# A change to a kernel

A Trainium2 kernel in Tile for eight cores. Each change is traced through the code before it is run; then its result is given, and at the end why.

## The inputs

From the reference program:

~~~python
D_MODEL = 1024
BATCH = 1
SEQ = 1024
DEPTH = 1
MEM_LEN = 256
SB_HEADS = 8
SB_HEAD_DIM = D_MODEL // 16
SB_WIDTH = SB_HEADS * SB_HEAD_DIM
SB_BLOCK = 128
RET_HEADS = 4
RET_QK_DIM = D_MODEL // 8
RET_V_DIM = 2 * RET_QK_DIM
RET_QK_WIDTH = RET_HEADS * RET_QK_DIM
RET_V_WIDTH = RET_HEADS * RET_V_DIM
RET_CHUNK = 128
ROPE_BASE = 10000.0
N_BRANCHES = 2
OFF_SB_Q = 0
OFF_SB_K = OFF_SB_Q + SB_WIDTH
OFF_SB_V = OFF_SB_K + SB_WIDTH
OFF_RET_Q = OFF_SB_V + SB_WIDTH
OFF_RET_K = OFF_RET_Q + RET_QK_WIDTH
OFF_RET_V = OFF_RET_K + RET_QK_WIDTH
OFF_RET_G = OFF_RET_V + RET_V_WIDTH
OFF_GATE = OFF_RET_G + RET_V_WIDTH
IN_WIDTH = OFF_GATE + N_BRANCHES * D_MODEL
MEM_HEADS = 4
MEM_HEAD_DIM = D_MODEL // MEM_HEADS
FFN_HIDDEN = -(-8 * D_MODEL // (3 * 256)) * 256
DN_ALPHA = (2.0 * DEPTH) ** 0.25
DN_BETA = (8.0 * DEPTH) ** -0.25
LN_EPS = 1e-5
kernel_name = "hybrid_stickbreak_retention_deepnorm"
_drawn_inputs = setup_float32
def setup_float32(seed: int = 0) -> dict:
    key = jax.random.key(0)
    ks = jax.random.split(key, 24)
    nrm = lambda k, shape: jax.random.normal(k, shape, jnp.float32)
    def dense(k, fan_in, fan_out, scale=1.0):
        return nrm(k, (DEPTH, fan_in, fan_out)) * (fan_in ** -0.5) * scale
    gain = lambda k: 1.0 + 0.02 * nrm(k, (DEPTH, D_MODEL))
    bias = lambda k, n: 0.02 * nrm(k, (DEPTH, n))
    col_scale = jnp.concatenate([
        jnp.ones((OFF_SB_V,), jnp.float32),
        jnp.full((SB_WIDTH,), DN_BETA, jnp.float32),
        jnp.ones((2 * RET_QK_WIDTH,), jnp.float32),
        jnp.full((RET_V_WIDTH,), DN_BETA, jnp.float32),
        jnp.ones((RET_V_WIDTH + N_BRANCHES * D_MODEL,), jnp.float32)])
    mem_kv_scale = jnp.concatenate([jnp.ones((D_MODEL,), jnp.float32),
                                    jnp.full((D_MODEL,), DN_BETA, jnp.float32)])
    return {
        "x": nrm(ks[0], (BATCH, SEQ, D_MODEL)),
        "mem": nrm(ks[1], (BATCH, MEM_LEN, D_MODEL)),
        "w_in": dense(ks[2], D_MODEL, IN_WIDTH) * col_scale,
        "b_gate": bias(ks[3], N_BRANCHES * D_MODEL),
        "w_sb_o": dense(ks[4], SB_WIDTH, D_MODEL),
        "w_ret_o": dense(ks[5], RET_V_WIDTH, D_MODEL),
        "w_mix_o": dense(ks[6], D_MODEL, D_MODEL, DN_BETA),
        "ln1_g": gain(ks[7]),
        "ln1_b": bias(ks[8], D_MODEL),
        "w_mem_q": dense(ks[9], D_MODEL, D_MODEL),
        "w_mem_kv": dense(ks[10], D_MODEL, 2 * D_MODEL) * mem_kv_scale,
        "w_mem_o": dense(ks[11], D_MODEL, D_MODEL, DN_BETA),
        "ln2_g": gain(ks[12]),
        "ln2_b": bias(ks[13], D_MODEL),
        "w_ffn_in": dense(ks[14], D_MODEL, 2 * FFN_HIDDEN, DN_BETA),
        "w_ffn_out": dense(ks[15], FFN_HIDDEN, D_MODEL, DN_BETA),
        "ln3_g": gain(ks[16]),
        "ln3_b": bias(ks[17], D_MODEL),
    }
def setup_float32(seed=0):
    import zlib
    import numpy as np
    out = dict(_drawn_inputs(seed))
    spreads = {}
    factors = {'b_gate': 38.346,
     'ln1_g': 7.769,
     'ln1_b': 8.092,
     'ln2_g': 7.929,
     'ln2_b': 7.542,
     'ln3_g': 8.162,
     'ln3_b': 8.212}
    for name, (base, spread) in spreads.items():
        noise = np.random.default_rng([zlib.crc32(name.encode()), seed]).standard_normal(out[name].shape)
        drawn = base * np.exp(spread * noise) if base else spread * noise
        out[name] = __import__('jax').numpy.asarray(drawn.astype(out[name].dtype))
    for name, factor in factors.items():
        out[name] = (out[name] * factor).astype(out[name].dtype)
    return out
def setup_inputs():
    return {k: jnp.asarray(v).astype(jnp.bfloat16) for k, v in setup_float32(0).items()}
~~~

## The kernel

This version passes the check below.

~~~python
import math
import ml_dtypes
import numpy as np
import concourse.bass as bass
from concourse import mybir
from concourse.libnrt import PhysicalAddress, get_dma_mask_from_physical, logical_to_physical_core_id
BF = mybir.dt.bfloat16
F32 = mybir.dt.float32
ACT = mybir.ActivationFunctionType
ALU = mybir.AluOpType
AX = mybir.AxisListType
ALPHA = 2.0 ** 0.25
EPS = 1e-5
GROUPS = [list(range(8))]
def input_shard_spec():
    return {}
def _chip(arm):
    base = arm.logical - arm.logical % 8
    return arm.logical % 8, [logical_to_physical_core_id(base + r, arm.node_id_4, trn_type="TRN2") for r in range(8)]
def _engines(src, dsts, per):
    free, got = 0xFFFF, {}
    for d in sorted(dsts, key=lambda d: bin(get_dma_mask_from_physical(src, d)).count("1")):
        ok = [e for e in range(16) if (free & get_dma_mask_from_physical(src, d)) >> e & 1][:per]
        assert len(ok) == per
        got[d] = sum(1 << e for e in ok)
        free &= ~got[d]
    return got
def _send_all(tc, cc, sem, pieces_of):
    for arm in tc.SwitchCoreId([mybir.EngineType.Pool]):
        rank, phys = _chip(arm)
        masks = _engines(phys[rank], phys, 2)
        transfers = []
        for r in range(8):
            pa = PhysicalAddress.from_phys(phys[r])
            transfers.append(bass.RemoteDMATransfer(
                dma_engine_mask=masks[phys[r]],
                pieces=[([a], [bass.Dst(b, rid=pa.rid, pnc=pa.pnc, write_sem=sem.sem)]) for a, b in pieces_of(rank, r)],
            ))
        cc.remote_dma_fused(transfers)
def _send_qk(tc, cc, sem, src, dst):
    for arm in tc.SwitchCoreId([mybir.EngineType.Pool]):
        rank, phys = _chip(arm)
        to = [phys[rank], phys[rank ^ 1]]
        masks = _engines(phys[rank], to, 8)
        cc.remote_dma_fused([bass.RemoteDMATransfer(
            dma_engine_mask=masks[d],
            pieces=[([src], [bass.Dst(dst[:, rank % 2, :], rid=PhysicalAddress.from_phys(d).rid, pnc=PhysicalAddress.from_phys(d).pnc, write_sem=sem.sem)])]) for d in to])
    cc.wait_inc(sem, 16, acquire=[dst[:]])
def _send_pair(tc, cc, sem, pieces):
    for arm in tc.SwitchCoreId([mybir.EngineType.Pool]):
        rank, phys = _chip(arm)
        peer = phys[rank ^ 1]
        pa = PhysicalAddress.from_phys(peer)
        cc.remote_dma_fused([bass.RemoteDMATransfer(
            dma_engine_mask=_engines(phys[rank], [peer], 8)[peer],
            pieces=[([a], [bass.Dst(b, rid=pa.rid, pnc=pa.pnc, write_sem=sem.sem)]) for a, b in pieces])])
    cc.wait_inc(sem, 8, acquire=[b for _, b in pieces])
def _consts():
    bf = ml_dtypes.bfloat16
    i = np.arange(128)
    ident = np.eye(128, dtype=np.float32)
    maskneg = np.where(i[None, :] >= i[:, None], -1e30, 0.0)
    mask01 = (i[None, :] >= i[:, None]).astype(np.float32)
    ones = np.ones((128, 128), np.float32)
    misc = np.concatenate([ident, maskneg, ones / 1024, ones / 256, ], 1).astype(bf)
    half = 64
    inv = (1.0 / (np.float32(10000.0) ** (np.arange(half, dtype=np.float32) / np.float32(half)))).astype(np.float32)
    ang = (np.arange(1024, dtype=np.float32)[:, None] * inv[None, :]).astype(np.float32)
    cos = np.cos(ang).T
    sin = np.sin(ang).T
    rope = np.concatenate([np.concatenate([cos, cos], 0), np.concatenate([sin, -sin], 0)], 1).astype(bf)
    lg = np.log1p(-np.exp2(-5.0 - np.arange(4, dtype=np.float64)))
    pos = np.arange(1024, dtype=np.float64)
    ksc = np.exp(lg[:, None] * (512.0 - pos)[None, :]) * (128.0 ** -0.5)
    ksc = ksc.reshape(4, 8, 128).transpose(0, 2, 1).astype(np.float32)
    isc = np.exp(lg[:, None] * (pos - 512.0)[None, :]).astype(bf)
    dec = np.where(mask01 > 0, np.exp(lg[:, None, None] * (i[None, None, :] - i[None, :, None])), 0.0) * (128.0 ** -0.5)
    return misc, rope, ksc, isc, dec.astype(np.float32)
def kernel(tc, ins, outs):
    nc = tc.nc
    out = outs[0]
    misc_np, rope_np, ksc_np, isc_np, dec_np = _consts()
    misc_d = nc.inline_tensor(misc_np, name="c_misc")
    rope_d = nc.inline_tensor(rope_np, name="c_rope")
    ksc_d = nc.inline_tensor(ksc_np, name="c_ksc")
    isc_d = nc.inline_tensor(isc_np, name="c_isc")
    dec_d = nc.inline_tensor(dec_np, name="c_dec")
    PE, AC = mybir.EngineType.PE, mybir.EngineType.Activation
    x = ins["x"][0]
    mem = ins["mem"][0]
    w_in = ins["w_in"][0]
    kt = lambda w: w.rearrange("(k p) c -> p k c", p=128)
    w_in_k = kt(w_in)
    pid = nc.sync.partition_id()
    head2 = pid // 2
    half = pid % 2
    tl = tc.sbuf_pool(name="tl", bufs=1)
    ra = tc.sbuf_pool(name="ringA", bufs=10)
    pp = tc.psum_pool(name="ps", bufs=1)
    with tl as tl, ra as ringA, pp as psp, tc.manual_schedule(engines={PE, AC, mybir.EngineType.SP, mybir.EngineType.Pool}):
        def ps(shape, dt=F32, tag="g", bufs=4):
            return psp.tile(shape, dt, name="ps", tag=tag, bufs=bufs)
        def slot(ring):
            return ring.tile([128, 8, 512], BF, name="wr", tag="wr")
        def load_cols(ring, w_k, c0, n=512):
            t = slot(ring)
            nc.sync.dma_start(out=t[:, :, 0:n], in_=w_k[:, :, c0:c0 + n])
            return t
        def load_after(ins_, load):
            tc.add_manual_dep(load.ins, ins_.ins.name, mybir.DependencyInfo(mybir.DependencyClass.Sync, mybir.DependencyReason.DATA), reason="an exchange first")
        def copy(e, out, in_):
            return nc.scalar.copy(out, in_) if e == "A" else nc.vector.tensor_copy(out, in_)
        def transpose_rows(dst, src, e):
            p = ps([128, 8, 128], BF, "t", 2)
            for k in range(8):
                nc.tensor.transpose(p[:, k, :], src[:, k * 128:(k + 1) * 128], ident)
            return copy(e, dst, p[:])
        def lin1(w, src, mn=4):
            p = ps([128, 4, 128])
            for m in range(mn):
                for k in range(8):
                    nc.tensor.matmul(p[:, m, :], w[:, k, m * 128:(m + 1) * 128], src[:, k, :], start=k == 0, stop=k == 7)
            return p
        def linT(dst_fn, wch, src, kn=8):
            for hf in range(len(wch)):
                p = ps([128, 4, 128])
                for m in range(4):
                    for k in range(kn):
                        nc.tensor.matmul(p[:, m, :], wch[hf][:, k, m * 128:(m + 1) * 128], src[:, k, :], start=k == 0, stop=k == kn - 1)
                dst_fn(hf, p)
        nc.scalar.preload_act_table_set("sigmoid_and_others")
        sbT = tl.tile([128, 4, 128], BF, name="sbT")
        rtT = tl.tile([128, 8, 128], BF, name="rtT")
        kv = tl.tile([128, 8, 512], BF, name="kv")
        gate = tl.tile([128, 16, 128], BF, name="gate")
        sg = tl.tile([128, 8, 128], BF, name="sg")
        xoT = tl.tile([128, 8, 128], BF, name="xoT")
        vT = tl.tile([128, 34], F32, name="vT")
        epsc = tl.tile([128, 1], F32, name="epsc")
        nc.gpsimd.memset(epsc[:], EPS)
        epsa = tl.tile([128, 1], F32, name="epsa")
        nc.gpsimd.memset(epsa[:], EPS / ALPHA ** 2)
        ln3 = tl.tile([128, 2, 1024], BF, name="ln3")
        misc = tl.tile([128, 4, 128], BF, name="misc")
        ident, maskneg, mean1024, mean256 = (misc[:, i, :] for i in range(4))
        IA = 1.0 / ALPHA
        with tc.sbuf_pool(name="p1", bufs=1) as p1:
            wgc = [p1.tile([128, 8, 128], BF, name="wgc%d" % t) for t in range(3)]
            xT = p1.tile([128, 8, 1024], BF, name="xT")
            wsbqk = p1.tile([128, 8, 2, 64], BF, name="wsbqk")
            wvv = p1.tile([128, 8, 192], BF, name="wvv")
            wrqk = p1.tile([128, 8, 128], BF, name="wrqk")
            krow = p1.tile([128, 8, 128], BF, name="krow")
            idle = krow[:, 0:4, :].rearrange("p a b -> p (a b)")
            nc.vector.memset(idle, 0.0)
            pw = ps([128, 512])
            def warm0(n):
                for _ in range(n):
                    nc.tensor.matmul(pw[:], idle[:, 0:128], idle, start=True, stop=True)
            warm0(13)
            def xT_in(r, n):
                nc.sync.dma_start_transpose(out=xT[:, :, r:r + n], in_=x[r:r + n, :])
            xT_in(0, 256)
            for t in range(2):
                nc.sync.dma_start(out=wsbqk[:, :, t, :], in_=w_in_k[:, :, bass.ds(pid * 64 + t * 512, 64)])
            xT_in(256, 256)
            nc.sync.dma_start(out=misc[:], in_=misc_d[:, :].rearrange("p (a b) -> p a b", b=128))
            nc.sync.dma_start(out=wvv[:, :, 0:64], in_=w_in_k[:, :, bass.ds(pid * 64 + 1024, 64)])
            nc.sync.dma_start(out=wvv[:, :, 64:192], in_=w_in_k[:, :, bass.ds(pid * 128 + 2560, 128)])
            xT_in(512, 256)
            xT_in(768, 256)
            nc.sync.dma_start_transpose(out=xoT[:], in_=x[bass.ds(pid * 128, 128), :])
            mslot = slot(ringA)
            wmkv = mslot[:, 0:4, :].rearrange("p a b -> p (a b)").rearrange("p (k t c) -> p k t c", k=8, t=2)
            memT = mslot[:, 4:8, :].rearrange("p a b -> p (a b)").rearrange("p (k c) -> p k c", k=8)
            nc.sync.dma_start_transpose(out=memT, in_=mem[:, :])
            nc.sync.dma_start(out=wrqk[:], in_=w_in_k[:, :, bass.ds(head2 * 128 + half * 512 + 1536, 128)])
            rope = p1.tile([128, 2, 1024], BF, name="rope")
            nc.sync.dma_start(out=rope[:], in_=rope_d[:, :].rearrange("p (a b) -> p a b", a=2))
            isc = p1.tile([128, 1024], BF, name="isc")
            nc.sync.dma_start(out=isc[:], in_=isc_d[bass.ds(head2, 1), :].broadcast_to([128, 1024]))
            dec = p1.tile([128, 128], F32, name="dec")
            nc.sync.dma_start(out=dec[:], in_=dec_d[bass.ds(head2, 1), :, :].rearrange("o p c -> (o p) c"))
            ksc = p1.tile([128, 8], F32, name="ksc")
            nc.sync.dma_start(out=ksc[:], in_=ksc_d[bass.ds(head2, 1), :, :].rearrange("o p c -> (o p) c"))
            vecs = tl.tile([34, 128], BF, name="vecs")
            nc.sync.dma_start(out=vecs[0:2, :], in_=ins["b_gate"][0].rearrange("(t a b) -> t a b", t=2, b=128)[:, bass.ds(pid, 1), :].rearrange("t o b -> (t o) b"))
            for i, nm in enumerate(("ln1_g", "ln1_b", "ln2_g", "ln2_b")):
                nc.sync.dma_start(out=vecs[2 + i * 8:10 + i * 8, :], in_=ins[nm][0].rearrange("(a b) -> a b", b=128))
            def load_gc(t):
                return nc.sync.dma_start(out=wgc[t][:], in_=w_in_k[:, :, bass.ds(pid * 128 + 3584 + t * 1024, 128)])
            load_gc(0)
            load_gc(1)
            qT = p1.tile([128, 1024], BF, name="qT")
            kT = p1.tile([128, 1024], BF, name="kT")
            nc.gpsimd.memset(qT[64:128, :], 0.0)
            nc.gpsimd.memset(kT[64:128, :], 0.0)
            vsb = p1.tile([128, 8, 64], BF, name="vsb")
            vrt = p1.tile([128, 8, 128], BF, name="vrt")
            def QK(r, n):
                p = ps([128, 512])
                for k in range(8):
                    nc.tensor.matmul(p[:, 0:n], wsbqk[:, k, :, :], xT[:, k, r:r + n], start=k == 0, stop=k == 7)
                nc.vector.tensor_scalar(qT[0:64, r:r + n], p[0:64, 0:n], 0.125, None, ALU.mult)
                nc.scalar.copy(kT[0:64, r:r + n], p[64:128, 0:n])
            def VV(r):
                p = ps([128, 2, 256])
                for j in range(2):
                    for k in range(8):
                        nc.tensor.matmul(p[:, j, 0:192], xT[:, k, (r + j) * 128:(r + j + 1) * 128], wvv[:, k, :], start=k == 0, stop=k == 7)
                nc.vector.tensor_copy(vsb[:, r:r + 2, :], p[:, :, 0:64])
                nc.scalar.copy(vrt[:, r:r + 2, :], p[:, :, 64:192])
            send_sb = p1.tile([64, 8, 128], BF, name="send_sb")
            send_rt = p1.tile([128, 8, 128], BF, name="send_rt")
            send_g = p1.tile([128, 3, 1024], BF, name="send_g")
            send_kv = p1.tile([128, 512], BF, name="send_kv")
            send_qk = p1.tile([128, 1024], BF, name="send_qk")
            W, WT = {}, {}
            def Z(i):
                K = (i + 1) * 128
                beta = p1.tile([128, 1024], BF, name="beta", bufs=3)
                rem = p1.tile([128, 1024], F32, name="rem", bufs=3)
                for c in range(0, K, 512):
                    n = min(512, K - c)
                    last = c + n == K
                    p = ps([128, 512], F32, "z", 2)
                    nc.tensor.matmul(p[:, 0:n], qT[:, i * 128:(i + 1) * 128], kT[:, c:c + n], start=True, stop=not last)
                    if last:
                        nc.tensor.matmul(p[:, n - 128:n], ident, maskneg, start=False, stop=True)
                    nc.scalar.activation(rem[:, c:c + n], p[:, 0:n], ACT.Sigmoid, scale=-1.0)
                    nc.scalar.activation(beta[:, c:c + n], p[:, 0:n], ACT.Sigmoid)
                R = p1.tile([128, 1024], BF, name="R", bufs=3)
                nc.gpsimd.memset(R[:, K - 1:K], 1.0)
                nc.vector.tensor_tensor_scan(R[:, K - 2::-1], rem[:, K - 1:0:-1], rem[:, K - 1:0:-1], 1.0, ALU.mult, ALU.min)
                if i < 4 or i > 5:
                    nc.gpsimd.tensor_tensor(beta[:, 0:K], beta[:, 0:K], R[:, 0:K], ALU.mult)
                else:
                    nc.vector.tensor_tensor(beta[:, 0:K], beta[:, 0:K], R[:, 0:K], ALU.mult)
                W[i] = beta
            def T(i, e):
                p = ps([128, 8, 128], BF, "t", 2)
                for j in range(i + 1):
                    nc.tensor.transpose(p[:, j, :], W[i][:, j * 128:(j + 1) * 128], ident)
                wT = p1.tile([128, 8, 128], BF, name="wT", bufs=2)
                WT[i] = wT
                return copy(e, wT[:, 0:i + 1, :], p[:, 0:i + 1, :])
            def PV(i):
                po = ps([64, 128])
                for j in range(i + 1):
                    nc.tensor.matmul(po[:], vsb[:, j, :], WT[i][:, j, :], start=j == 0, stop=j == i)
                nc.vector.tensor_copy(send_sb[:, i, :], po[:])
            rqk = p1.tile([128, 2, 1024], BF, name="rqk")
            rq, rk = rqk[:, 0, :], rqk[:, 1, :]
            rqs = p1.tile([128, 1024], BF, name="rqs")
            def RP(c):
                sl = slice(c * 512, (c + 1) * 512)
                p = ps([128, 512])
                for k in range(8):
                    nc.tensor.matmul(p[:], wrqk[:, k, :], xT[:, k, sl], start=k == 0, stop=k == 7)
                raw = p1.tile([128, 512], BF, name="rraw", bufs=2)
                nc.scalar.copy(raw[:], p[:])
                ta = p1.tile([128, 512], BF, name="ra", bufs=2)
                tb = p1.tile([128, 512], BF, name="rb", bufs=2)
                nc.vector.tensor_tensor(tb[0:64, :], raw[64:128, :], rope[64:128, 1, sl], ALU.mult)
                nc.vector.tensor_tensor(tb[64:128, :], raw[0:64, :], rope[0:64, 1, sl], ALU.mult)
                nc.vector.tensor_tensor(ta[:], raw[:], rope[:, 0, sl], ALU.mult)
                return nc.vector.tensor_tensor(send_qk[:, sl], ta[:], tb[:], ALU.add)
            def RQS():
                nc.vector.tensor_tensor(rqs[:], rq, isc[:], ALU.mult)
            st = p1.tile([128, 8, 128], BF, name="st")
            state = p1.tile([128, 7, 128], BF, name="state")
            def KR():
                p = ps([128, 8, 128], BF, "t", 2)
                for j in range(7):
                    nc.tensor.transpose(p[:, j, :], rk[:, j * 128:(j + 1) * 128], ident)
                nc.vector.tensor_tensor(krow[:, 0:7, :], p[:, 0:7, :], ksc[:, 0:7].unsqueeze(2).broadcast_to([128, 7, 128]), ALU.mult)
            def SD(h):
                p = ps([128, 4, 128])
                for a in range(4):
                    n = h * 4 + a
                    nc.tensor.matmul(p[:, a, :], rk[:, n * 128:(n + 1) * 128], rq[:, n * 128:(n + 1) * 128], start=True, stop=True)
                nc.vector.tensor_tensor(st[:, h * 4:h * 4 + 4, :], p[:], dec[:].unsqueeze(1).broadcast_to([128, 4, 128]), ALU.mult)
            def SN():
                for h in range(2):
                    ns = range(4) if h == 0 else range(4, 7)
                    p = ps([128, 4, 128])
                    for n in ns:
                        for j in range(n + 1):
                            nc.tensor.matmul(p[:, n % 4, :], krow[:, j, :], vrt[:, j, :], start=j == 0, stop=j == n)
                    nc.scalar.copy(state[:, ns[0]:ns[-1] + 1, :], p[:, 0:len(ns), :])
            def RO(h):
                p = ps([128, 4, 128])
                for a in range(4):
                    n = h * 4 + a
                    nc.tensor.matmul(p[:, a, :], vrt[:, n, :], st[:, n, :], start=True, stop=n == 0)
                    if n:
                        nc.tensor.matmul(p[:, a, :], state[:, n - 1, :], rqs[:, n * 128:(n + 1) * 128], start=False, stop=True)
                return copy("AV"[h], send_rt[:, h * 4:h * 4 + 4, :], p[:])
            def MK():
                p = ps([128, 512])
                for k in range(8):
                    nc.tensor.matmul(p[:, 0:256], wmkv[:, k, 0, :], memT[:, k, :], start=k == 0, stop=k == 7)
                for m in range(2):
                    for k in range(8):
                        nc.tensor.matmul(p[:, 256 + m * 128:384 + m * 128], memT[:, k, m * 128:(m + 1) * 128], wmkv[:, k, 1, :], start=k == 0, stop=k == 7)
                return nc.vector.tensor_copy(send_kv[:], p[:])
            def VECS():
                pv = ps([128, 64], BF, "t", 2)
                nc.tensor.transpose(pv[:, 0:34], vecs[:], ident[0:34, 0:34])
                nc.vector.tensor_copy(vT[:], pv[:, 0:34])
            def GT(t):
                for c in range(2):
                    sl = slice(c * 512, (c + 1) * 512)
                    p = ps([128, 512])
                    for k in range(8):
                        nc.tensor.matmul(p[:], wgc[t][:, k, :], xT[:, k, sl], start=k == 0, stop=k == 7)
                    if t:
                        nc.scalar.activation(send_g[:, t, sl], p[:], ACT.Sigmoid, bias=vT[:, t - 1:t])
                    else:
                        e = p1.tile([128, 512], F32, name="sgt")
                        nc.scalar.activation(e[:], p[:], ACT.Sigmoid)
                        nc.vector.tensor_tensor(send_g[:, t, sl], p[:], e[:], ALU.mult)
            QK(0, 256); warm0(2); Z(0); QK(256, 256); Z(1); Z(2); VV(0); Z(3); VV(2); T(0, "V"); T(1, "A"); PV(0); QK(512, 256); T(2, "V"); PV(1); QK(768, 256)
            Z(7); RP(0); T(3, "A"); PV(2); after_qk = RP(1)
            ca = tc.collective(replica_groups=GROUPS, shared_outs=[rqk[:], kv[:], sbT[:], rtT[:], sg[:], gate[:]], sems=5)
            cc = ca.__enter__()
            token = tl.tile([1, 1], F32, name="token")
            def sent():
                return nc.gpsimd.memset(token[:], 0.0)
            rows = lambda r: slice(r * 128, (r + 1) * 128)
            _send_qk(tc, cc, cc.sems[2], send_qk[:], rqk)
            w_mkv_k = kt(ins["w_mem_kv"][0])
            for t in range(2):
                i_ = nc.sync.dma_start(out=wmkv[:, :, t, :], in_=w_mkv_k[:, :, bass.ds(pid * 128 + t * 1024, 128)])
                load_after(sent(), i_) if t == 0 else None
            load_gc(2)
            wsbo_t = slot(ringA)
            wsbo = wsbo_t[:].rearrange("p (k h) c -> p k (h c)", h=2)
            nc.sync.dma_start(out=wsbo, in_=kt(ins["w_sb_o"][0]))
            Z(6); PV(3); VV(4); Z(5); VECS(); VV(6); T(7, "A"); GT(0); PV(7); Z(4); GT(1)
            _send_all(tc, cc, cc.sems[3], lambda rank, r: [
                (send_g[:, 0, rows(r)], sg[:, rank, :]), (send_g[:, 1, rows(r)], gate[:, rank, :])])
            cc.wait_inc(cc.sems[3], 16, acquire=[sg[:], gate[:, 0:8, :]])
            wro = [slot(ringA) for i in range(2)]
            load_after(sent(), nc.sync.dma_start(out=wro[0][:], in_=kt(ins["w_ret_o"][0])[:, :, 0:512]))
            T(6, "A"); KR(); RQS(); PV(6); SD(0); T(5, "A"); SD(1); SN(); PV(5); T(4, "A"); RO(0); PV(4); RO(1)
            _send_all(tc, cc, cc.sems[1], lambda rank, r: [
                (send_rt[:, r, :], rtT[:, rank, :]),
                (send_sb[:, r, :], sbT[(rank % 2) * 64:(rank % 2) * 64 + 64, rank // 2, :])])
            cc.wait_inc(cc.sems[1], 16, acquire=[sbT[:], rtT[:]])
            load_after(sent(), nc.sync.dma_start(out=wro[1][:], in_=kt(ins["w_ret_o"][0])[:, :, 512:1024]))
            wmix = [load_cols(ringA, kt(ins["w_mix_o"][0]), 0)]
            GT(2)
            nc.scalar.preload_act_table_set("natural_log_exp_and_others")
            _send_all(tc, cc, cc.sems[4], lambda rank, r: [(send_g[:, 2, rows(r)], gate[:, 8 + rank, :])])
            cc.wait_inc(cc.sems[4], 16, acquire=[gate[:, 8:16, :]])
            wmix.append(slot(ringA))
            load_after(sent(), nc.sync.dma_start(out=wmix[1][:], in_=kt(ins["w_mix_o"][0])[:, :, 512:1024]))
            wmq = [load_cols(ringA, kt(ins["w_mem_q"][0]), i * 512) for i in range(2)]
            MK()
            _send_all(tc, cc, cc.sems[0], lambda rank, r: [(send_kv[:], kv[:, rank, :])])
            cc.wait_inc(cc.sems[0], 16, acquire=[kv[:]])
            wmo = [slot(ringA) for i in range(2)]
            for i in range(2):
                i_ = nc.sync.dma_start(out=wmo[i][:], in_=kt(ins["w_mem_o"][0])[:, :, i * 512:(i + 1) * 512])
                load_after(sent(), i_) if i == 0 else None
            ca.__exit__(None, None, None)
        with tc.sbuf_pool(name="tl2", bufs=1, reuse_waits="tile") as tl2, tc.sbuf_pool(name="ringB", bufs=7, reuse_waits="tile") as ringB:
            def a2(name):
                return tl2.tile([128, 8, 128], BF, name=name, tag="a2", bufs=6)
            def f2(name, shape):
                return tl2.tile(shape, F32, name=name, tag="f2" + str(math.prod(shape) // 65536), bufs=3)
            hT = tl2.tile([128, 2, 11, 128], BF, name="hT")
            nc.sync.dma_start(out=ln3[:, 0, :], in_=ins["ln3_g"][0].partition_broadcast(128))
            nc.sync.dma_start(out=ln3[:, 1, :], in_=ins["ln3_b"][0].partition_broadcast(128))
            w_fi_k = kt(ins["w_ffn_in"][0])
            order = [ringB] * 7 + [ringA] * 2
            wfi = []
            def load_fi(g):
                n = 256 if g < 5 else 128
                t = slot(order[g])
                wfi.append(t)
                return [nc.sync.dma_start(out=t[:, :, a * n:(a + 1) * n], in_=w_fi_k[:, :, bass.ds(half * 1408 + a * 2816 + g * 256, n)]) for a in range(2)][0]
            wfi = []
            for g in range(4):
                load_fi(g)
            def rstd_of(dst, var, eps):
                nc.scalar.activation(dst, var, ACT.Ln, bias=eps[:])
                nc.scalar.activation(dst, dst, ACT.Exp, scale=-0.5)
            def residual(src):
                p = [ps([128, 512], F32, "z", 2) for _ in range(2)]
                for k in range(8):
                    o = slice((k % 4) * 128, (k % 4 + 1) * 128)
                    nc.tensor.matmul(p[k // 4][:, o], src[:, k, :], ident, start=k % 4 == 0, stop=False, skip_group_check=True)
                return p
            px = residual(xoT)
            rt2 = a2("rt2")
            nc.vector.tensor_tensor(rt2[:], rtT[:], rtT[:], ALU.mult)
            pm = ps([128, 4, 128])
            pq = ps([128, 4, 128])
            for src, p in ((rtT, pm), (rt2, pq)):
                for h in range(4):
                    for e in range(2):
                        nc.tensor.matmul(p[:, h, :], mean256, src[:, 2 * h + e, :], start=e == 0, stop=e == 1)
            msq = f2("msq", [128, 4, 128])
            nc.scalar.activation(msq[:], pm[:], ACT.Square)
            tn = tl2.tile([128, 4, 2, 128], F32, name="tn", tag="f4", bufs=2)
            bc2 = lambda a, n=4: a.unsqueeze(2).broadcast_to([128, n, 2, 128])
            r4 = rtT[:].rearrange("p (h e) c -> p h e c", e=2)
            nc.vector.tensor_tensor(tn[:], r4, bc2(pm[:]), ALU.subtract)
            var = f2("var", [128, 4, 128])
            nc.vector.tensor_tensor(var[:], pq[:], msq[:], ALU.subtract)
            rs = f2("rs", [128, 4, 128])
            rstd_of(rs[:], var[:], epsc)
            yr = a2("yr")
            tnf = tn[:].rearrange("p h e c -> p (h e) c")
            nc.vector.tensor_tensor(tnf, tnf, sg[:], ALU.mult)
            for hf in range(2):
                nc.vector.tensor_tensor(yr[:, 4 * hf:4 * hf + 4, :].rearrange("p (h e) c -> p h e c", e=2), tn[:, 2 * hf:2 * hf + 2], bc2(rs[:, 2 * hf:2 * hf + 2, :], 2), ALU.mult)
            mi = a2("mi")
            y_sb = tl2.tile([128, 8, 128], F32, name="ysb", tag="f4", bufs=2)
            linT(lambda hf, p: nc.vector.scalar_tensor_tensor(y_sb[:, hf * 4:(hf + 1) * 4, :], p[:], IA, gate[:, hf * 4:(hf + 1) * 4, :], ALU.mult, ALU.mult), [wsbo[:, :, 0:512], wsbo[:, :, 512:1024]], sbT, kn=4)
            def ret_out(hf, p):
                t = f2("rot", [128, 4, 128])
                for q in range(2):
                    s = slice(q * 2, q * 2 + 2)
                    ss = slice(hf * 4 + q * 2, hf * 4 + q * 2 + 2)
                    nc.vector.scalar_tensor_tensor(t[:, s, :], p[:, s, :], IA, gate[:, 8 + ss.start:8 + ss.stop, :], ALU.mult, ALU.mult)
                    nc.vector.tensor_tensor(mi[:, ss, :], y_sb[:, ss, :], t[:, s, :], ALU.add)
            linT(ret_out, wro, yr)
            def warm(n):
                p = ps([128, 512])
                for _ in range(n):
                    nc.tensor.matmul(p[:], ident, misc[:, 0:4, :], start=True, stop=True)
            def rows_mm(p, wch, src, ks, cs=(0, 1), last=False):
                for k in ks:
                    for c in cs:
                        nc.tensor.matmul(p[c][:], src[:, k, :], wch[c][:, k, :], start=False, stop=last and k == ks[-1], skip_group_check=True)
            def ln_stats(p, st6):
                mv = tl2.tile([128, 2], F32, name="mv")
                nc.vector.bn_aggr(mv[:], st6[:])
                rs = tl2.tile([128, 1], F32, name="rs3")
                rstd_of(rs[:], mv[:, 1:2], epsa)
                return mv, rs
            def rows_ln(dst, p, wch, src, gi, bi):
                st6 = tl2.tile([128, 2, nc.vector.BN_STATS_DIM], F32, name="st6")
                for c in range(2):
                    rows_mm(p, wch, src, (6, 7), (c,), True)
                    nc.vector.bn_stats(st6[:, c, :], p[c][:])
                warm(4)
                mv, rs = ln_stats(p, st6)
                nmr = tl2.tile([128, 1], F32, name="nmr")
                nc.vector.scalar_tensor_tensor(nmr[:], mv[:, 0:1], -1.0, rs[:], ALU.mult, ALU.mult)
                yb = a2("yb")[:].rearrange("p a b -> p (a b)")
                nc.vector.tensor_scalar(yb[:, 0:512], p[0][:], mv[:, 0:1], rs[:, 0:1], ALU.subtract, ALU.mult)
                nc.scalar.activation(yb[:, 512:1024], p[1][:], ACT.Identity, scale=rs[:, 0:1], bias=nmr[:, 0:1])
                for c in range(2):
                    t = ps([128, 4, 128], BF, "t", 2)
                    for m in range(4):
                        nc.tensor.transpose(t[:, m, :], yb[:, (c * 4 + m) * 128:(c * 4 + m + 1) * 128], ident)
                    for m in range(4):
                        k = c * 4 + m
                        g, b = vT[:, gi + k:gi + k + 1], vT[:, bi + k:bi + k + 1]
                        if c:
                            last = nc.scalar.activation(dst[:, k, :], t[:, m, :], ACT.Identity, scale=g, bias=b)
                        else:
                            nc.vector.tensor_scalar(dst[:, k, :], t[:, m, :], g, b, ALU.mult, ALU.add)
                return last
            KORD = (0, 4, 1, 5, 2, 6, 3, 7)
            def cols_mm(banks, per, w_of, src, after):
                M = len(banks) * per
                for k in KORD[:4]:
                    for m in range(M):
                        nc.tensor.matmul(banks[m // per][:, m % per, :], w_of(m, k), src[:, k, :], start=k == 0 and m % per == 0, stop=False, skip_group_check=True)
                for m in range(M):
                    for k in KORD[4:]:
                        nc.tensor.matmul(banks[m // per][:, m % per, :], w_of(m, k), src[:, k, :], start=False, stop=k == 7, skip_group_check=True)
                    after(m)
            x1T = a2("x1T")
            rows_mm(px, wmix, mi, range(6))
            rows_ln(x1T, px, wmix, mi, 2, 10)
            mq = a2("mq")
            P = a2("P")[:].rearrange("p (a b) c -> p a (b c)", b=2)
            pT = a2("pT")[:].rearrange("p (a b) c -> p a b c", b=2)
            oT = a2("oT")
            mx = tl2.tile([128, 4], F32, name="mx")
            nmx = tl2.tile([128, 4], F32, name="nmx")
            sm = tl2.tile([128, 4], F32, name="sm")
            rc = tl2.tile([128, 4], F32, name="rc")
            def scores(h):
                p = ps([128, 256])
                for d in range(2):
                    nc.tensor.matmul(p[:], mq[:, 2 * h + d, :], kv[:, 2 * h + d, 0:256], start=d == 0, stop=d == 1)
                hs = slice(h, h + 1)
                nc.vector.reduce_max(mx[:, hs], p[:], AX.X)
                nc.vector.tensor_scalar(nmx[:, hs], mx[:, hs], -0.0625, None, ALU.mult)
                pe = f2("pe", [128, 256])
                nc.scalar.activation(pe[:], p[:], ACT.Exp, bias=nmx[:, hs], scale=0.0625, accum_out=sm[:, hs])
                nc.vector.reciprocal(rc[:, hs], sm[:, hs])
                nc.vector.tensor_scalar(P[:, h, :], pe[:], rc[:, hs], None, ALU.mult)
            def probs_t(h):
                p = ps([128, 2, 128], BF, "t", 2)
                for m in range(2):
                    nc.tensor.transpose(p[:, m, :], P[:, h, m * 128:(m + 1) * 128], ident)
                copy("AV"[h % 2], pT[:, h, :, :], p[:])
            def mem_o(h):
                p = ps([128, 2, 128])
                for e in range(2):
                    for m in range(2):
                        nc.tensor.matmul(p[:, e, :], kv[:, 2 * h + e, 256 + m * 128:384 + m * 128], pT[:, h, m, :], start=m == 0, stop=m == 1)
                if h % 2:
                    nc.scalar.activation(oT[:, 2 * h:2 * h + 2, :], p[:], ACT.Copy, scale=IA)
                else:
                    nc.vector.tensor_scalar(oT[:, 2 * h:2 * h + 2, :], p[:], IA, None, ALU.mult)
            mqp = [ps([128, 2, 128]) for _ in range(4)]
            def mq_out(m):
                if m % 2:
                    copy("AV"[m // 2 % 2], mq[:, m - 1:m + 1, :], mqp[m // 2][:])
                if m in (3, 5):
                    scores((m - 3) // 2)
            cols_mm(mqp, 2, lambda m, k: wmq[m // 4][:, k, (m % 4) * 128:(m % 4 + 1) * 128], x1T, mq_out)
            px = residual(x1T)
            scores(2)
            probs_t(0)
            scores(3)
            probs_t(1)
            mem_o(0)
            mem_o(1)
            rows_mm(px, wmo, oT, range(4))
            probs_t(2)
            probs_t(3)
            mem_o(2)
            mem_o(3)
            rows_mm(px, wmo, oT, (4, 5))
            x2T = a2("x2T")
            rows_ln(x2T, px, wmo, oT, 18, 26)
            xpT = a2("xpT")
            got = [tl2.tile([128, 512], BF, name="got%d" % c) for c in range(2)]
            evs = [slot(ringA) for _ in range(2)]
            ev = [evs[c // 2][:].rearrange("p a b -> p (a b)")[:, (c % 2) * 2048:(c % 2 + 1) * 2048].rearrange("p (r f) -> p r f", r=8) for c in range(4)]
            cx = tc.collective(replica_groups=GROUPS, shared_outs=[xpT[:], got[0][:], got[1][:], evs[0][:], evs[1][:]], sems=7)
            cc = cx.__enter__()
            _send_pair(tc, cc, cc.sems[0], [(x2T[:], xpT[:])])
            load_after(sent(), load_fi(4))
            load_fi(5)
            wfo = []
            for g in range(3):
                n = 4 if g < 2 else 3
                t = slot(order[6 + g])
                tv = t[:].rearrange("p (a h) c -> p a (h c)", h=2)
                nc.sync.dma_start(out=tv[:, 0:n, :], in_=ins["w_ffn_out"][0][bass.ds(half * 1408 + g * 512, n * 128), :].rearrange("(k p) c -> p k c", p=128))
                wfo.append(tv)
            def ffn_act(o, g, p, n=2):
                t = tl2.tile([128, 2, 128], F32, name="fsi", bufs=2)
                nc.scalar.activation(t[:, 0:n, :], p[:, 0:n, :], ACT.Silu)
                nc.vector.scalar_tensor_tensor(hT[:, o, 2 * g:2 * g + n, :], t[:, 0:n, :], IA, p[:, n:2 * n, :], ALU.mult, ALU.mult)
            nc.scalar.preload_act_table_set("silu_and_others")
            for o, src in ((0, x2T), (1, xpT)):
                pf = [ps([128, 4, 128]) for _ in range(2)]
                cols_mm(pf, 4, lambda m, k: wfi[m // 4][:, k, (m % 4) * 128:(m % 4 + 1) * 128], src, lambda m: ffn_act(o, m // 4, pf[m // 4]) if m % 4 == 3 else None)
                for g in range(2, 6):
                    ffn_act(o, g, lin1(wfi[g], src, 4 if g < 5 else 2), 2 if g < 5 else 1)
            nc.scalar.preload_act_table_set("natural_log_exp_and_others")
            py = residual(x2T)
            pp_ = [ps([128, 512]) for _ in range(2)]
            part = [tl2.tile([128, 512], BF, name="part%d" % c) for c in range(2)]
            def ffn_out(o, p, c, ks, first, last):
                for k in ks:
                    nc.tensor.matmul(p[c][:], hT[:, o, k, :], wfo[k // 4][:, k % 4, c * 512:(c + 1) * 512], start=first and k == 0, stop=last and k == ks[-1], skip_group_check=True)
            for c in range(2):
                ffn_out(1, pp_, c, range(11), True, True)
                cs = slice(c * 512, (c + 1) * 512)
                copy("VA"[c], part[c][:], pp_[c][:])
                _send_pair(tc, cc, cc.sems[1 + c], [(part[c][:], got[c][:])])
            st6 = tl2.tile([128, 4, nc.vector.BN_STATS_DIM], F32, name="st6q")
            Q = [slice(q * 256, q * 256 + 256) for q in range(4)]
            pq_ = lambda q: py[q // 2][:, Q[q % 2]]
            def out_q(q, ks):
                for k in ks:
                    nc.tensor.matmul(pq_(q), hT[:, 0, k, :], wfo[k // 4][:, k % 4, Q[q]], start=False, stop=False, skip_group_check=True)
                nc.tensor.matmul(pq_(q), ident, got[q // 2][:, Q[q % 2]], start=False, stop=True, skip_group_check=True)
            ffn_out(0, py, 0, range(11), False, False)
            ffn_out(0, py, 1, range(4), False, False)
            nc.tensor.matmul(py[0][:], ident, got[0][:], start=False, stop=True, skip_group_check=True)
            for q in range(2):
                nc.vector.bn_stats(st6[:, q, :], pq_(q))
            for q in (2, 3):
                out_q(q, range(4, 11))
                nc.vector.bn_stats(st6[:, q, :], pq_(q))
            mv, rs3 = ln_stats(py, st6)
            yo = a2("yo")[:].rearrange("p a b -> p (a b)")
            nmr = tl2.tile([128, 1], F32, name="nmr")
            yz = tl2.tile([128, 256], F32, name="yz")
            nc.vector.scalar_tensor_tensor(yz[:], pq_(0), mv[:, 0:1], ln3[:, 0, Q[0]], ALU.subtract, ALU.mult)
            nc.vector.scalar_tensor_tensor(nmr[:], mv[:, 0:1], -1.0, rs3[:], ALU.mult, ALU.mult)
            nc.vector.scalar_tensor_tensor(yo[:, Q[0]], yz[:], rs3[:, 0:1], ln3[:, 1, Q[0]], ALU.mult, ALU.add)
            for q in (1, 2, 3):
                yn = tl2.tile([128, 256], BF, name="yn", bufs=2)
                nc.scalar.activation(yn[:], pq_(q), ACT.Identity, scale=rs3[:, 0:1], bias=nmr[:, 0:1])
                nc.vector.tensor_tensor(yn[:], yn[:], ln3[:, 0, Q[q]], ALU.mult)
                nc.vector.tensor_tensor(yo[:, Q[q]], yn[:], ln3[:, 1, Q[q]], ALU.add)
            for arm in tc.SwitchCoreId([mybir.EngineType.Pool]):
                rank, phys = _chip(arm)
                if rank == 0:
                    n = sum(bin(get_dma_mask_from_physical(phys[r], phys[0])).count("1") for r in range(1, 8))
                    for c in range(4):
                        cc.wait_inc(cc.sems[3 + c], n, acquire=[ev[c]])
                else:
                    pa = PhysicalAddress.from_phys(phys[0])
                    for c in range(4):
                        cc.remote_dma_fused([bass.RemoteDMATransfer(
                            dma_engine_mask=get_dma_mask_from_physical(phys[rank], phys[0]),
                            pieces=[([yo[:, Q[c]]], [bass.Dst(ev[c][:, rank, :], rid=pa.rid, pnc=pa.pnc, write_sem=cc.sems[3 + c].sem)])])])
            cx.__exit__(None, None, None)
            with tc.If(pid == 0):
                for c in range(4):
                    nc.sync.dma_start(out=out[0].rearrange("(r p) f -> p r f", p=128)[:, 1:8, Q[c]], in_=ev[c][:, 1:8, :])
                    if c == 1:
                        nc.sync.dma_start(out=out[0, 0:128, :], in_=yo)
~~~

## The check

Each version is built for the chip and then run in the instruction-level simulator with its race detector on. The run must end, and the outputs must be finite and agree with the reference within bounds. A version can fail by a data race, a semaphore race, a deadlock, NaN or inf, wrong values, a read of memory that it has not written, or a refusal by the build. The simulator fills memory that was never written with NaN and refuses most reads of bytes that still belong to an earlier tile. Tile gives a tile its slot at its first write; tiles of one tag take their slots in the order in which the code first writes them, while other ready work may be reordered; a deadlock over slots is found when the kernel is built.

## Change 1, to the kernel above

~~~diff
--- before.py
+++ after.py
@@ -143,6 +143,7 @@
         ln3 = tl.tile([128, 2, 1024], BF, name="ln3")
         misc = tl.tile([128, 4, 128], BF, name="misc")
         ident, maskneg, mean1024, mean256 = (misc[:, i, :] for i in range(4))
+        send_kv = tl.tile([128, 512], BF, name="send_kv")
         IA = 1.0 / ALPHA
         with tc.sbuf_pool(name="p1", bufs=1) as p1:
             wgc = [p1.tile([128, 8, 128], BF, name="wgc%d" % t) for t in range(3)]
@@ -161,22 +162,23 @@
             def xT_in(r, n):
                 nc.sync.dma_start_transpose(out=xT[:, :, r:r + n], in_=x[r:r + n, :])
             xT_in(0, 256)
+            pid_a = nc.scalar.partition_id()
             for t in range(2):
-                nc.sync.dma_start(out=wsbqk[:, :, t, :], in_=w_in_k[:, :, bass.ds(pid * 64 + t * 512, 64)])
+                nc.scalar.dma_start(out=wsbqk[:, :, t, :], in_=w_in_k[:, :, bass.ds(pid_a * 64 + t * 512, 64)])
+            nc.scalar.dma_start(out=wvv[:, :, 0:64], in_=w_in_k[:, :, bass.ds(pid_a * 64 + 1024, 64)])
+            nc.scalar.dma_start(out=wvv[:, :, 64:192], in_=w_in_k[:, :, bass.ds(pid_a * 128 + 2560, 128)])
             xT_in(256, 256)
             nc.sync.dma_start(out=misc[:], in_=misc_d[:, :].rearrange("p (a b) -> p a b", b=128))
-            nc.sync.dma_start(out=wvv[:, :, 0:64], in_=w_in_k[:, :, bass.ds(pid * 64 + 1024, 64)])
-            nc.sync.dma_start(out=wvv[:, :, 64:192], in_=w_in_k[:, :, bass.ds(pid * 128 + 2560, 128)])
             xT_in(512, 256)
             xT_in(768, 256)
+            nc.sync.dma_start(out=wrqk[:], in_=w_in_k[:, :, bass.ds(head2 * 128 + half * 512 + 1536, 128)])
+            rope = p1.tile([128, 2, 1024], BF, name="rope")
+            nc.sync.dma_start(out=rope[:], in_=rope_d[:, :].rearrange("p (a b) -> p a b", a=2))
             nc.sync.dma_start_transpose(out=xoT[:], in_=x[bass.ds(pid * 128, 128), :])
             mslot = slot(ringA)
             wmkv = mslot[:, 0:4, :].rearrange("p a b -> p (a b)").rearrange("p (k t c) -> p k t c", k=8, t=2)
             memT = mslot[:, 4:8, :].rearrange("p a b -> p (a b)").rearrange("p (k c) -> p k c", k=8)
             nc.sync.dma_start_transpose(out=memT, in_=mem[:, :])
-            nc.sync.dma_start(out=wrqk[:], in_=w_in_k[:, :, bass.ds(head2 * 128 + half * 512 + 1536, 128)])
-            rope = p1.tile([128, 2, 1024], BF, name="rope")
-            nc.sync.dma_start(out=rope[:], in_=rope_d[:, :].rearrange("p (a b) -> p a b", a=2))
             isc = p1.tile([128, 1024], BF, name="isc")
             nc.sync.dma_start(out=isc[:], in_=isc_d[bass.ds(head2, 1), :].broadcast_to([128, 1024]))
             dec = p1.tile([128, 128], F32, name="dec")
@@ -213,7 +215,6 @@
             send_sb = p1.tile([64, 8, 128], BF, name="send_sb")
             send_rt = p1.tile([128, 8, 128], BF, name="send_rt")
             send_g = p1.tile([128, 3, 1024], BF, name="send_g")
-            send_kv = p1.tile([128, 512], BF, name="send_kv")
             send_qk = p1.tile([128, 1024], BF, name="send_qk")
             W, WT = {}, {}
             def Z(i):
@@ -281,13 +282,17 @@
                     nc.tensor.matmul(p[:, a, :], rk[:, n * 128:(n + 1) * 128], rq[:, n * 128:(n + 1) * 128], start=True, stop=True)
                 nc.vector.tensor_tensor(st[:, h * 4:h * 4 + 4, :], p[:], dec[:].unsqueeze(1).broadcast_to([128, 4, 128]), ALU.mult)
             def SN():
+                sums = p1.tile([128, 1024], F32, name="rem", bufs=3)
+                sn = sums[:].rearrange("p (n c) -> p n c", c=128)
                 for h in range(2):
                     ns = range(4) if h == 0 else range(4, 7)
                     p = ps([128, 4, 128])
                     for n in ns:
-                        for j in range(n + 1):
-                            nc.tensor.matmul(p[:, n % 4, :], krow[:, j, :], vrt[:, j, :], start=j == 0, stop=j == n)
-                    nc.scalar.copy(state[:, ns[0]:ns[-1] + 1, :], p[:, 0:len(ns), :])
+                        nc.tensor.matmul(p[:, n % 4, :], krow[:, n, :], vrt[:, n, :], start=True, stop=True)
+                    nc.scalar.copy(sn[:, ns[0]:ns[-1] + 1, :], p[:, 0:len(ns), :])
+                for n in range(1, 7):
+                    nc.gpsimd.tensor_tensor(sn[:, n, :], sn[:, n, :], sn[:, n - 1, :], ALU.add)
+                nc.scalar.copy(state[:], sn[:, 0:7, :])
             def RO(h):
                 p = ps([128, 4, 128])
                 for a in range(4):
@@ -303,7 +308,7 @@
                 for m in range(2):
                     for k in range(8):
                         nc.tensor.matmul(p[:, 256 + m * 128:384 + m * 128], memT[:, k, m * 128:(m + 1) * 128], wmkv[:, k, 1, :], start=k == 0, stop=k == 7)
-                return nc.vector.tensor_copy(send_kv[:], p[:])
+                return nc.scalar.copy(send_kv[:], p[:])
             def VECS():
                 pv = ps([128, 64], BF, "t", 2)
                 nc.tensor.transpose(pv[:, 0:34], vecs[:], ident[0:34, 0:34])
@@ -320,8 +325,8 @@
                         e = p1.tile([128, 512], F32, name="sgt")
                         nc.scalar.activation(e[:], p[:], ACT.Sigmoid)
                         nc.vector.tensor_tensor(send_g[:, t, sl], p[:], e[:], ALU.mult)
-            QK(0, 256); warm0(2); Z(0); QK(256, 256); Z(1); Z(2); VV(0); Z(3); VV(2); T(0, "V"); T(1, "A"); PV(0); QK(512, 256); T(2, "V"); PV(1); QK(768, 256)
-            Z(7); RP(0); T(3, "A"); PV(2); after_qk = RP(1)
+            QK(0, 256); warm0(1); Z(0); VV(0); QK(256, 256); Z(1); VV(2); Z(2); Z(3); QK(512, 256); T(0, "V"); T(1, "A"); PV(0); QK(768, 256); T(2, "V"); PV(1); VV(4)
+            Z(7); T(3, "A"); PV(2); RP(0); Z(6); PV(3); VV(6); RP(1)
             ca = tc.collective(replica_groups=GROUPS, shared_outs=[rqk[:], kv[:], sbT[:], rtT[:], sg[:], gate[:]], sems=5)
             cc = ca.__enter__()
             token = tl.tile([1, 1], F32, name="token")
@@ -337,13 +342,13 @@
             wsbo_t = slot(ringA)
             wsbo = wsbo_t[:].rearrange("p (k h) c -> p k (h c)", h=2)
             nc.sync.dma_start(out=wsbo, in_=kt(ins["w_sb_o"][0]))
-            Z(6); PV(3); VV(4); Z(5); VECS(); VV(6); T(7, "A"); GT(0); PV(7); Z(4); GT(1)
+            VECS(); Z(5); T(7, "A"); GT(0); PV(7); Z(4); T(6, "A"); GT(1)
             _send_all(tc, cc, cc.sems[3], lambda rank, r: [
                 (send_g[:, 0, rows(r)], sg[:, rank, :]), (send_g[:, 1, rows(r)], gate[:, rank, :])])
             cc.wait_inc(cc.sems[3], 16, acquire=[sg[:], gate[:, 0:8, :]])
             wro = [slot(ringA) for i in range(2)]
             load_after(sent(), nc.sync.dma_start(out=wro[0][:], in_=kt(ins["w_ret_o"][0])[:, :, 0:512]))
-            T(6, "A"); KR(); RQS(); PV(6); SD(0); T(5, "A"); SD(1); SN(); PV(5); T(4, "A"); RO(0); PV(4); RO(1)
+            KR(); RQS(); PV(6); SN(); SD(0); T(5, "A"); SD(1); PV(5); T(4, "A"); RO(0); PV(4); RO(1)
             _send_all(tc, cc, cc.sems[1], lambda rank, r: [
                 (send_rt[:, r, :], rtT[:, rank, :]),
                 (send_sb[:, r, :], sbT[(rank % 2) * 64:(rank % 2) * 64 + 64, rank // 2, :])])
@@ -357,14 +362,6 @@
             wmix.append(slot(ringA))
             load_after(sent(), nc.sync.dma_start(out=wmix[1][:], in_=kt(ins["w_mix_o"][0])[:, :, 512:1024]))
             wmq = [load_cols(ringA, kt(ins["w_mem_q"][0]), i * 512) for i in range(2)]
-            MK()
-            _send_all(tc, cc, cc.sems[0], lambda rank, r: [(send_kv[:], kv[:, rank, :])])
-            cc.wait_inc(cc.sems[0], 16, acquire=[kv[:]])
-            wmo = [slot(ringA) for i in range(2)]
-            for i in range(2):
-                i_ = nc.sync.dma_start(out=wmo[i][:], in_=kt(ins["w_mem_o"][0])[:, :, i * 512:(i + 1) * 512])
-                load_after(sent(), i_) if i == 0 else None
-            ca.__exit__(None, None, None)
         with tc.sbuf_pool(name="tl2", bufs=1, reuse_waits="tile") as tl2, tc.sbuf_pool(name="ringB", bufs=7, reuse_waits="tile") as ringB:
             def a2(name):
                 return tl2.tile([128, 8, 128], BF, name=name, tag="a2", bufs=6)
@@ -403,23 +400,32 @@
                     for e in range(2):
                         nc.tensor.matmul(p[:, h, :], mean256, src[:, 2 * h + e, :], start=e == 0, stop=e == 1)
             msq = f2("msq", [128, 4, 128])
-            nc.scalar.activation(msq[:], pm[:], ACT.Square)
-            tn = tl2.tile([128, 4, 2, 128], F32, name="tn", tag="f4", bufs=2)
-            bc2 = lambda a, n=4: a.unsqueeze(2).broadcast_to([128, n, 2, 128])
-            r4 = rtT[:].rearrange("p (h e) c -> p h e c", e=2)
-            nc.vector.tensor_tensor(tn[:], r4, bc2(pm[:]), ALU.subtract)
             var = f2("var", [128, 4, 128])
-            nc.vector.tensor_tensor(var[:], pq[:], msq[:], ALU.subtract)
-            rs = f2("rs", [128, 4, 128])
-            rstd_of(rs[:], var[:], epsc)
+            rs = a2("rs")
+            tn = a2("tn")
             yr = a2("yr")
-            tnf = tn[:].rearrange("p h e c -> p (h e) c")
-            nc.vector.tensor_tensor(tnf, tnf, sg[:], ALU.mult)
+            e2 = lambda a: a.rearrange("p (h e) c -> p h e c", e=2)
+            bc2 = lambda a: a.unsqueeze(2).broadcast_to([128, 2, 2, 128])
             for hf in range(2):
-                nc.vector.tensor_tensor(yr[:, 4 * hf:4 * hf + 4, :].rearrange("p (h e) c -> p h e c", e=2), tn[:, 2 * hf:2 * hf + 2], bc2(rs[:, 2 * hf:2 * hf + 2, :], 2), ALU.mult)
+                h2, h4 = slice(2 * hf, 2 * hf + 2), slice(4 * hf, 4 * hf + 4)
+                nc.scalar.activation(msq[:, h2, :], pm[:, h2, :], ACT.Square)
+                nc.vector.tensor_tensor(var[:, h2, :], pq[:, h2, :], msq[:, h2, :], ALU.subtract)
+                nc.scalar.activation(var[:, h2, :], var[:, h2, :], ACT.Ln, bias=epsc[:])
+                nc.scalar.activation(rs[:, h2, :], var[:, h2, :], ACT.Exp, scale=-0.5)
+                nc.vector.tensor_tensor(e2(tn[:, h4, :]), e2(rtT[:, h4, :]), bc2(pm[:, h2, :]), ALU.subtract)
+                nc.vector.tensor_tensor(tn[:, h4, :], tn[:, h4, :], sg[:, h4, :], ALU.mult)
+                nc.vector.tensor_tensor(e2(yr[:, h4, :]), e2(tn[:, h4, :]), bc2(rs[:, h2, :]), ALU.mult)
             mi = a2("mi")
             y_sb = tl2.tile([128, 8, 128], F32, name="ysb", tag="f4", bufs=2)
             linT(lambda hf, p: nc.vector.scalar_tensor_tensor(y_sb[:, hf * 4:(hf + 1) * 4, :], p[:], IA, gate[:, hf * 4:(hf + 1) * 4, :], ALU.mult, ALU.mult), [wsbo[:, :, 0:512], wsbo[:, :, 512:1024]], sbT, kn=4)
+            MK()
+            _send_all(tc, cc, cc.sems[0], lambda rank, r: [(send_kv[:], kv[:, rank, :])])
+            cc.wait_inc(cc.sems[0], 16, acquire=[kv[:]])
+            wmo = [slot(ringA) for i in range(2)]
+            for i in range(2):
+                i_ = nc.sync.dma_start(out=wmo[i][:], in_=kt(ins["w_mem_o"][0])[:, :, i * 512:(i + 1) * 512])
+                load_after(sent(), i_) if i == 0 else None
+            ca.__exit__(None, None, None)
             def ret_out(hf, p):
                 t = f2("rot", [128, 4, 128])
                 for q in range(2):
~~~

### Trace

1. The hunks, in the diff's order:
 - `send_kv` moves from `p1` to `tl`, 1024 B per partition.
 - `wsbqk` and `wvv` loads move to the ACT queue with `pid_a`; `wrqk` and `rope` loads move ahead of `xoT` and `memT`.
 - `SN` forms one product per chunk, and Pool takes the prefix sums in a `rem`-tagged F32 tile.
 - `MK` evacuates on ACT.
 - Order of Z, VV, QK, T, PV, RP, SN changes; warm0(2) becomes warm0(1).
 - `MK()`, the `sems[0]` exchange, the `wmo` loads and `ca.__exit__` move past the closing of `p1`, behind the first `linT`.
 - The retention norm runs per half; `rs` and `tn` become BF16 tiles of tag `a2`.

2. Space, in bytes. `tl`: 1024+2048+8192+4096+2048+2048+160+64+4096+1024+256+32 = 25088, plus 1024 for `send_kv` = 26112. `ringA` 81920 gives 108032. `p1` without `send_kv`: weights, xT, krow, rope, isc, dec, ksc 38432; qT to vrt 7168; sends 12288; beta, rem, R 24576; wT, rqk, rqs 10240; rraw, ra, rb 6144; st, state, sgt 5888; total 104736. The sum is 212768 against about 212,800. The move is neutral here. In the second phase 108032 + ringB 57344 + hT 5632 + a2 12288 + f2 tags 9216 + f4 8192 + got, part, fsi, yz, yn 8192 + about 400 small is about 209300. It grows by 1024 and fits.

3. ACT loads. Does a plain load beside `xT_in` transposes corrupt anything? By the DMA page of the Trainium skill a transpose next to ordinary DMAs needs nothing; every transpose here stays on SP. `pid_a` is ACT's own register value, and the slices match the old ones: `pid_a * 64 + t * 512`, `+1024`, and `* 128 + 2560`. These DMAs write fresh tiles, so ACT waits for no earlier access to those tiles. `wrqk` and `rope` are both issued before `RP(0)`.

4. Data order in the new sequence. Z(0) needs columns 0:128 from QK(0). Z(2) and Z(3) follow QK(256, 256). VV(0) and VV(2) fill `vsb` 0..3 before PV(3). QK(768) precedes Z(7). PV(7) needs `vsb` 0..7, and VV(4) and VV(6) both precede it. VECS precedes GT(1), which reads `vT`. KR precedes SN, and RP(1) precedes `_send_qk`. Each read has its writer first.

5. Slots of `beta` (3). Writes run 0,1,2,3,7,6,5,4. Z(3) takes Z(0)'s slot, freed by T(0). ACT stalls in Z(3); can PE reach T(0)? PE first does QK(512), whose `g` tile is the sixth (pw, QK0, VV0, QK256, VV2, QK512) and takes QK0's bank, evacuated earlier. T(0) then runs, so the stall ends. Z(7) takes slot 1 after T(1); Z(6) slot 2 after T(2); Z(5) slot 0 after T(3); Z(4) slot 1 after T(7). No cycle.

6. Slots of `wT` (2). T order is 0,1,2,3,7,6,5,4. T(2) follows PV(0), T(3) follows PV(1), T(7) follows PV(2), the moved T(6) follows PV(3), T(5) follows PV(7), T(4) follows PV(6). All the releases precede on PE.

7. `SN`. `sums` is the ninth `rem` tile, slot 2, last used by Z(6), whose scan is done. For h=0, n = 0..3 write `sn[:, 0:4]`; for h=1, n = 4..6 write `sn[:, 4:7]`. Each product has its own `start=True, stop=True`; a later start in the bank clears bits only, and no group is left open. Pool: n=1 gives S0+S1, n=3 adds the finished sum 2, n=6 ends with S0..S6. `state[n]` equals the old sum. `sn[:, 7]` is never read.

8. Are Pool's adds safe back to back? The GPSIMD page warns of reads of partitions another core wrote; here each core reads its own 16 partitions, and Tile also places the dependency. The operands are SBUF, legal for Pool. The adds stand behind `wait_inc(sems[3])`, which needs only sends that every core issues earlier; nothing before those sends reads `state`. ACT's `copy(state[:], ...)` waits for Pool, while Pool waits only for ACT copies issued before.

9. Halved norm. h2 is 0:2 then 2:4, h4 is 0:4 then 4:8. `pq` is the only PSUM input of `var`, and `pm` the only one of `tn`. The two engines reading the `pm` bank are the bank × quadrant hazard of the PSUM page; it is a same-tile, same-bank pair, which Tile serializes. The variance stays F32 through Ln; `rs` and `tn` round to BF16, about 0.4 percent at most, then feed a BF16 `yr` anyway. This is small against a BF16 pipeline.

10. Slots of `a2` (6): rt2 0, rs 1, tn 2, yr 3, mi 4, yb 5, x1T 0, mq 1, P 2, pT 3, oT 4, yb 5, x2T 0, xpT 1, yo 2. x1T's last reader, `residual(x1T)`, precedes x2T's write. mq's last reader, scores(3), precedes the exchange into xpT. P is dead before yo.

11. Moved `MK`. It reads `memT` and `wmkv`, both in `mslot` of `ringA`, alive. Ring order is still mslot, wsbo, wro×2, wmix×2, wmq×2, wmo×2 = 10, then `evs` reuses mslot and wsbo after their readers. MK's `g` tile follows pm, pq and two linT tiles and takes a bank freed by readers that stand ahead of it. `send_kv` is in `tl`, so it outlives `p1`. `scores` still comes after `wait_inc(sems[0], acquire=[kv[:]])`.

12. Can the later loads cycle? SP now issues ln3 and wfi 0..3 before `wmo`. wfi waits for `p1` tiles under `reuse_waits="tile"`; their printed accessors all stand ahead of the close. `wmo` waits for `sent()`, behind MK, which needs no wfi.

13. What went with the removed block? `ca.__exit__` no longer precedes the reuse of `p1` bytes. `rqk`, a shared output, is in `p1`. Its incoming writes are landed by `wait_inc(sem, 16, acquire=[dst[:]])`, and its readers follow. The sources send_g, send_rt, send_sb and send_qk may be overwritten by tl2 and ringB before the exit. `wait_inc` covers arrivals from peers, not this core's own outgoing reads. They are printed operands of `remote_dma_fused`, so a tile's release depends on that access. Whether exit itself touches `rqk`, or alone waits for send completion, is not in the printed lines; no fault is asserted from it.

14. Weighing. Slots, banks, sums, shapes and operands all close. The riskiest new access is tl2 or ringB writing over the `p1` send buffers and `rqk` with the collective open; `reuse_waits="tile"` together with `acquire=[dst[:]]` closes it as far as printed. If this fails, a race or a build-time deadlock around that region is the likely form. The forecast is a pass.

Verdict before the run: it passes the check (chance of passing: 66 in 100).

### Result

The version passed the check.

## Why change 1 passed

A near version deadlocked:

~~~text
concourse.bass_interp.DeadlockException: Deadlock detected!
Core 0, ins I-2773, BassTilePoolBoundary (release boundary of pool p1) from kernel.py::147 deadlocked waiting for instruction I-3087, InstRemoteDMAHostgenTriggerAnt from kernel.py::39 to complete in instruction I-2773
Core 0, ins I-2773, BassTilePoolBoundary (release boundary of pool p1) from kernel.py::147 deadlocked waiting for instruction I-3314, InstRemoteDMAHostgenTriggerAnt from kernel.py::39 to complete in instruction I-2773
Core 0, ins I-2773, BassTilePoolBoundary (release boundary of pool p1) from kernel.py::147 deadlocked waiting for instruction I-3241, InstRemoteDMAHostgenTriggerAnt from kernels/tile_own_0ac975af4c
~~~

From that version to this one:

~~~diff
--- before.py
+++ after.py
@@ -144,4 +144,5 @@
         misc = tl.tile([128, 4, 128], BF, name="misc")
         ident, maskneg, mean1024, mean256 = (misc[:, i, :] for i in range(4))
+        send_kv = tl.tile([128, 512], BF, name="send_kv")
         IA = 1.0 / ALPHA
         with tc.sbuf_pool(name="p1", bufs=1) as p1:
@@ -215,5 +216,4 @@
             send_rt = p1.tile([128, 8, 128], BF, name="send_rt")
             send_g = p1.tile([128, 3, 1024], BF, name="send_g")
-            send_kv = p1.tile([128, 512], BF, name="send_kv")
             send_qk = p1.tile([128, 1024], BF, name="send_qk")
             W, WT = {}, {}
~~~

`MK()` and its `_send_all` now stand after `p1` has closed, and they write and read `send_kv`. The new line `send_kv = tl.tile([128, 512], BF, name="send_kv")` keeps that buffer in a pool still open there. The sends left in `p1` (`send_qk`, `send_g`, `send_rt`, `send_sb`) are all issued before the close.

The near version kept `send_kv = p1.tile(...)`. Its message says that `release boundary of pool p1` waits for several `InstRemoteDMAHostgenTriggerAnt`. These are likely the per-rank arms of the `send_kv` exchange; the message does not name the buffer.

The return edge comes from the code and is likely, since no printed line of the message gives it. `rt2 = a2("rt2")` lies in `tl2`, which takes space that `p1` frees. The PE queue runs the matmuls on `rt2` before those of `MK()`, and the send needs the copy that ends `MK()`. So the boundary waits for the send and the send waits for the boundary.

The deciding rule comes from the message: a pool's release waits for accesses of its tiles, including a send written after the close. `reuse_waits="tile"` did not spare the near version. The build raised this deadlock; the near version on a chip is not run.

The trace in hindsight. The forecast was right. Step 11 decided it: "`send_kv` is in `tl`, so it outlives `p1`". Step 12 gave the other half, that the printed accessors of `p1` stand ahead of the close.

Step 8 is false in "The adds stand behind `wait_inc(sems[3])`": by default `wait_inc` executes nothing and holds no engine, so on Pool the adds follow only the work queued there before them (send triggers, memsets and the multiplies of `Z`), and they wait for the ACT copies into `sn`.

Step 9 is false in "about 0.4 percent at most": `tn` rounds twice and `rs` once, at up to about 0.4 percent each, so about 1.2 percent.

Step 13 rested on left-out lines for what the exit does; the pass settles that doubt, and the precision one, in the simulator only.

To carry over. When an exchange is moved past the close of a pool, check that each buffer it sends from lives in a pool still open there, and whether the work feeding the send needs space that the closed pool must release.
